# A change to a kernel

A Trainium2 kernel in Tile for eight cores. Each change is traced through the code before it is run; then its result is given, and at the end why.

## The inputs

From the reference program:

~~~python
D_MODEL = 1024
BATCH = 1
SEQ = 2048
DEPTH = 2
CHUNK = 64
PLE_DIM = 256
N_A = DEPTH // 2
N_B = DEPTH - N_A
POOL_WINDOWS = (2, 4, 8, 16)
N_POOL_GROUPS = len(POOL_WINDOWS)
POOL_GROUP_DIM = D_MODEL // N_POOL_GROUPS
POOL_WMAX = max(POOL_WINDOWS)
SB_HEADS = 16
SB_HEAD_DIM = D_MODEL // SB_HEADS
SB_SCALE = SB_HEAD_DIM ** -0.5
Q_BLOCK = 128
EPS = 1e-6
kernel_name = "yoco_pool_stickbreaking_hybrid"
_drawn_inputs = setup_float32
def setup_float32(seed: int = 0) -> dict:
    key = jax.random.key(0)
    ks = jax.random.split(key, 20)
    D, C = D_MODEL, POOL_GROUP_DIM
    f32 = jnp.float32
    def nrm(k, shape, fan_in, gain=1.0):
        return jax.random.normal(k, shape, f32) * (gain * fan_in ** -0.5)
    def gain(k, shape):
        return 1.0 + 0.05 * jax.random.normal(k, shape, f32)
    return {
        "x": jax.random.normal(ks[0], (BATCH, SEQ, D), f32),
        "p": jax.random.normal(ks[1], (DEPTH, BATCH, SEQ, PLE_DIM), f32),
        "a_norm": gain(ks[2], (N_A, D)),
        "a_w_in": nrm(ks[3], (N_A, D, 2 * D), D),
        "a_w_group": nrm(ks[4], (N_A, N_POOL_GROUPS, C, C), C),
        "a_scale": gain(ks[5], (N_A, D)),
        "a_w_out": nrm(ks[6], (N_A, D, D), D, 0.5),
        "kv_norm": gain(ks[7], (D,)),
        "w_kv": nrm(ks[8], (D, 2 * D), D),
        "k_norm": gain(ks[9], (SB_HEAD_DIM,)),
        "b_norm": gain(ks[10], (N_B, D)),
        "b_w_in": nrm(ks[11], (N_B, D, 2 * D), D),
        "b_q_norm": gain(ks[12], (N_B, SB_HEAD_DIM)),
        "b_w_out": nrm(ks[13], (N_B, D, D), D, 0.5),
        "ple_w": nrm(ks[14], (DEPTH, PLE_DIM, D), PLE_DIM, 0.5),
        "ple_gate_w": nrm(ks[15], (DEPTH, D, D), D),
    }
def setup_float32(seed=0):
    import zlib
    import numpy as np
    out = dict(_drawn_inputs(seed))
    spreads = {}
    factors = {'a_norm': 3.169,
     'a_scale': 4.426,
     'kv_norm': 6.002,
     'k_norm': 8.0,
     'b_norm': 5.954,
     'b_q_norm': 8.0}
    for name, (base, spread) in spreads.items():
        noise = np.random.default_rng([zlib.crc32(name.encode()), seed]).standard_normal(out[name].shape)
        drawn = base * np.exp(spread * noise) if base else spread * noise
        out[name] = __import__('jax').numpy.asarray(drawn.astype(out[name].dtype))
    for name, factor in factors.items():
        out[name] = (out[name] * factor).astype(out[name].dtype)
    return out
def setup_inputs():
    return {k: jnp.asarray(v).astype(jnp.bfloat16) for k, v in setup_float32(0).items()}
~~~

## The kernel

This version passes the check below.

~~~python
import numpy as np
import ml_dtypes
import concourse.bass as bass
import concourse.tile as tile
from concourse import mybir
from contextlib import ExitStack
F32 = mybir.dt.float32
BF16 = mybir.dt.bfloat16
F16 = mybir.dt.float16
I32 = mybir.dt.int32
ACT = mybir.ActivationFunctionType
ALU = mybir.AluOpType
AX = mybir.AxisListType
PSUM = bass.MemoryType.PSUM
D = 1024
KT = 8
EPS = 1e-6
NC = 8
GROUPS = [list(range(8))]
WINDOWS = (2, 4, 8, 16)
def input_shard_spec() -> dict[str, tuple]:
    return {}
SEG = 64
ORD = (0, 4, 1, 5, 2, 6, 3, 7)
def _band_tables():
    t = np.arange(128)[None, :]
    s = np.arange(128)[:, None]
    k = np.arange(16)[:, None]
    th = np.arange(16)[None, :]
    def one(first, segs):
        size = 128 // segs
        main = np.zeros((128, 4, 128), np.float32)
        halo = np.zeros((32, 4, segs, 16), np.float32)
        out = np.zeros((128, 640), np.float32)
        for g, w in enumerate(WINDOWS):
            cnt = np.minimum(t + 1, w) if first else np.full_like(t, w)
            main[:, g] = np.where((s <= t) & (s > t - w) & (s // size == t // size), 1.0 / cnt, 0.0) - (s == t)
            if not first:
                for x in range(segs):
                    lo = 16 * (x + 2 - segs)
                    halo[lo:lo + 16, g, x] = np.where(k - 16 > th - w, 1.0 / w, 0.0)
        out[:, 0:512] = main.reshape(128, 512)
        out[:32, 512:512 + 64 * segs] = halo.reshape(32, 64 * segs)
        return out
    return np.concatenate([one(c == 0, 1) for c in range(NC)] + [one(False, 2)], axis=0)
def _const_table():
    ident = np.eye(128, dtype=np.float32)
    flip = ident[::-1].copy()
    swap = np.roll(ident, SEG, axis=0)
    flip64 = flip @ swap
    p = np.arange(128)[:, None]
    c = np.arange(128)[None, :]
    mask = np.where(c <= p, -1e30, 0.0)
    step = np.where(p == c + 1, 1.0, 0.0) - ident
    ones = np.where(p == 0, 1.0, 0.0) + 0.0 * c
    edge = np.where((p == 0) & (c == 127), 1.0, 0.0)
    bf = np.concatenate([mask, swap @ mask, ident], axis=1).astype(ml_dtypes.bfloat16).view(np.uint16)
    hf = np.concatenate([ident, flip, flip64, swap, step, ones, edge, swap @ step, swap @ ones, swap @ edge],
                        axis=1).astype(np.float16).view(np.uint16)
    return np.concatenate([bf, hf], axis=1).view(ml_dtypes.bfloat16)
def kernel(tc: tile.TileContext, ins: dict, outs: list) -> None:
    nc = tc.nc
    out = outs[0]
    bands_d = nc.inline_tensor(_band_tables().astype(np.float16), name="bands")
    const_d = nc.inline_tensor(_const_table(), name="consts")
    pid = nc.sync.partition_id()
    outer, stage_a = ExitStack(), ExitStack()
    def pool(es, name, bufs, **kw):
        return es.enter_context(tc.tile_pool(name=name, bufs=bufs, **kw))
    cp = pool(outer, "const", 1)
    kp = pool(outer, "keep", 1)
    sp = pool(outer, "small", 2)
    b1p = pool(outer, "b1", 2)
    bk = pool(outer, "b1keep", 1)
    psB = pool(outer, "psB", 2, space=PSUM)
    wa = pool(stage_a, "wA", 1)
    aa = pool(stage_a, "actA", 1)
    psA = pool(stage_a, "psA", 3, space=PSUM)
    consts = cp.tile([128, 13 * 128], BF16, name="consts_sb")
    nc.scalar.dma_start(out=consts[:, 256:512], in_=const_d[:, 256:512])
    ident = consts[:, 256:384]
    masks = [consts[:, 128 * n:128 * n + 128] for n in range(2)]
    (ident16, flip16, flip64, swap16, step16, ones16, edge16, step16s, ones16s, edge16s) = [
        consts[:, 128 * n:128 * n + 128].bitcast(F16) for n in range(3, 13)]
    band_sb = [cp.tile([128, 640], F16, name=f"band{h}") for h in range(2)]
    grow = cp.tile([32, 128], BF16, name="grow")
    hrow = cp.tile([2, 128], BF16, name="hrow")
    for n, src in enumerate([ins["a_norm"][0, :], ins["a_scale"][0, :], ins["b_norm"][0, :], ins["kv_norm"][:]]):
        nc.scalar.dma_start(out=grow[8 * n:8 * n + 8, :], in_=src.rearrange("(kt p) -> kt p", p=128))
    x_sb = [aa.tile([128, D], BF16, name=f"x{h}") for h in range(2)]
    xh_sb = [aa.tile([128, D], BF16, name=f"xo{h}", tag=f"sg{h}") for h in range(2)]
    warm = cp.tile([128, 1], F32, name="warm")
    nc.vector.memset(warm[:], 0.0)
    nc.scalar.activation(warm[:], warm[:], ACT.Sigmoid)
    for h in range(2):
        for q in range(1, 4):
            nc.gpsimd.memset(xh_sb[h][32 * q:32 * q + 32, :], 0.0)
    def rows(dst, src, h):
        if h == 0:
            nc.sync.dma_start(out=dst[:, :], in_=src[bass.ds(pid * 128, 128), :])
        else:
            for x in range(2):
                nc.sync.dma_start(out=dst[64 * x:64 * x + 64, :], in_=src[bass.ds(pid * 64 + 1024 + 512 * x, 64), :])
    def load_x(h):
        rows(x_sb[h], ins["x"][0], h)
        if h == 0:
            prev = (pid + 15) % 16
            nc.sync.dma_start(out=xh_sb[h][0:32, :], in_=ins["x"][0, bass.ds(prev * 128 + 96, 32), :])
        else:
            for x in range(2):
                nc.sync.dma_start(out=xh_sb[h][16 * x:16 * x + 16, :],
                                  in_=ins["x"][0, bass.ds(pid * 64 + 1008 + 512 * x, 16), :])
    def load_w(p_, src, cols, name, splits=1, after=None):
        w = p_.tile([128, src.shape[0] // 128, cols], BF16, tag=name, name=name)
        v = src.rearrange("(kt p) n -> p kt n", p=128)
        step = cols // splits
        for s in range(splits):
            ld = nc.sync.dma_start(out=w[:, :, s * step:(s + 1) * step], in_=v[:, :, s * step:(s + 1) * step])
            if after is not None:
                tc.add_manual_dep(ld.ins, after.ins.name,
                                  mybir.DependencyInfo(mybir.DependencyClass.Sync, mybir.DependencyReason.DATA),
                                  reason="load behind the exchange")
        return w
    load_x(0)
    nc.sync.dma_start(out=band_sb[0][:], in_=bands_d[bass.ds(pid * 128, 128), :])
    w_in = wa.tile([128, KT, 2048], BF16, name="w_in")
    w_in_v = ins["a_w_in"][0].rearrange("(kt p) n -> p kt n", p=128)
    for s in range(4):
        nc.sync.dma_start(out=w_in[:, :, s * 512:(s + 1) * 512], in_=w_in_v[:, :, s * 512:(s + 1) * 512])
        if s == 0:
            load_x(1)
            nc.sync.dma_start(out=band_sb[1][:], in_=bands_d[1024:1152, :])
    w_grp = wa.tile([128, 4, 2, 256], BF16, name="w_grp")
    nc.sync.dma_start(out=w_grp[:], in_=ins["a_w_group"][0].rearrange("g (ct p) d -> p g ct d", p=128))
    w_out = load_w(wa, ins["a_w_out"][0], D, "w_out", 2)
    p_sb = []
    for h in range(2):
        pt = aa.tile([128, 256], BF16, name=f"p0{h}")
        rows(pt, ins["p"][0, 0], h)
        p_sb.append(pt)
    for n, src in enumerate([ins["k_norm"].rearrange("(o h p) -> o h p", o=1, h=1),
                             ins["b_q_norm"].rearrange("o (h p) -> o h p", h=1)]):
        nc.sync.dma_start(out=hrow[n:n + 1, :].rearrange("o (h p) -> o h p", h=2), in_=src.to_broadcast([1, 2, 64]))
    ple0 = load_w(wa, ins["ple_w"][0], D, "ple0")
    gate0 = load_w(wa, ins["ple_gate_w"][0], D, "gate0", 2)
    nc.sync.dma_start(out=consts[:, 512:], in_=const_d[:, 512:])
    nc.sync.dma_start(out=consts[:, 0:256], in_=const_d[:, 0:256])
    w4r = bk.tile([128, KT, 512], BF16, name="w4r", tag="kv")
    w4 = kp.tile([128, KT, 512], F16, name="w4")
    for n, (src, off) in enumerate([
        (ins["b_w_in"][0], 0), (ins["w_kv"], 0), (ins["w_kv"], 1024), (ins["b_w_in"][0], 1024),
    ]):
        v = src.rearrange("(kt p) n -> p kt n", p=128)
        nc.sync.dma_start(out=w4r[:, :, n * 128:(n + 1) * 128], in_=v[:, :, bass.ds(pid * 128 + off, 128)])
    ple1 = load_w(kp, ins["ple_w"][1], D, "ple1")
    p1_sb = []
    for h in range(2):
        pt = kp.tile([128, 256], BF16, name=f"p1{h}")
        rows(pt, ins["p"][1, 0], h)
        p1_sb.append(pt)
    zeros = cp.tile([128, 1], F32, name="zeros")
    nc.gpsimd.memset(zeros[:], 0.0)
    gps0 = psA.tile([128, 1024], BF16, tag="d0", name="gT")
    nc.tensor.transpose(gps0[:, 0:32], grow[:], ident[0:32, 0:32])
    gains = cp.tile([128, 32], F32, name="gains")
    nc.vector.tensor_copy(gains[:], gps0[:, 0:32])
    a_norm, a_scale = gains[:, 0:8], gains[:, 8:16]
    def rsqrt(ss, n, inv, tag):
        v = sp.tile([128, n], F32, name="rs_v", tag=f"{tag}v")
        nc.vector.tensor_scalar(v[:], ss, inv, EPS, op0=ALU.mult, op1=ALU.add)
        y = sp.tile([128, n], I32, name="rs_y", tag=f"{tag}y")
        nc.vector.tensor_scalar(y[:], v[:].bitcast(I32), -0.5, float(0x5F3759DF), op0=ALU.mult, op1=ALU.add)
        yf = y[:].bitcast(F32)
        t = sp.tile([128, n], F32, name="rs_t", tag=f"{tag}t")
        for _ in range(2):
            nc.vector.scalar_tensor_tensor(t[:], yf, -0.5, v[:], op0=ALU.mult, op1=ALU.mult)
            nc.vector.tensor_tensor(t[:], t[:], yf, op=ALU.mult)
            nc.vector.scalar_tensor_tensor(yf, t[:], 1.5, yf, op0=ALU.add, op1=ALU.mult)
        return yf
    def transposes(src, perm, dst_ps, n=KT):
        for kt in range(n):
            nc.tensor.transpose(dst_ps[:, kt * 128:(kt + 1) * 128], src[:, kt * 128:(kt + 1) * 128], perm)
    class Stream:
        def __init__(self, act, ps, sfx):
            self.act, self.ps, self.sfx = act, ps, sfx
            self.n = 0
        def sb(self, shape, dtype, tag, name=None):
            self.n += 1
            return self.act.tile(shape, dtype, tag=f"{tag}{self.sfx}", name=f"{name or tag}{self.sfx}_{self.n}")
        def d(self, dtype=F32):
            self.n += 1
            return self.ps.tile([128, 512 if dtype == F32 else 1024], dtype, tag=f"d{self.sfx}",
                                name=f"d{self.sfx}_{self.n}")
    def phase_a(h, S):
        stat = cp.tile([128, 2], F32, name=f"statA{h}")
        nc.vector.memset(stat[:], 1.0)
        junk = S.sb([128, D], BF16, "xab")
        junk2 = S.sb([128, D], BF16, "hn")
        nc.vector.tensor_tensor_reduce(junk[:], x_sb[h][:], x_sb[h][:], 1.0, 0.0, ALU.mult, ALU.add, stat[:, 0:1])
        nc.scalar.activation(junk2[0:32, :], xh_sb[h][0:32, :], ACT.Square, accum_out=stat[0:32, 1:2])
        rA = rsqrt(stat[:], 2, 1.0 / D, f"rA{h}")
        segs = 1 + h
        hw = 640 + 64 * segs
        bs = S.sb([128, 768], F16, "xs")
        nc.vector.tensor_scalar(bs[:, 0:512], band_sb[h][:, 0:512], rA[:, 0:1], None, op0=ALU.mult)
        nc.vector.tensor_scalar(bs[:, 640:hw], band_sb[h][:, 512:hw - 128], rA[:, 1:2], None, op0=ALU.mult)
        nc.vector.tensor_scalar(bs[:, 512:640], ident16, rA[:, 0:1], None, op0=ALU.mult)
        yield "stat"
        hpT = S.sb([128, KT, 512], F16, "hpT")
        for kt in range(KT):
            ps = S.d()
            nc.tensor.matmul(ps[:], lhsT=x_sb[h][:, kt * 128:(kt + 1) * 128], rhs=bs[:, 0:512],
                             start=True, stop=False, skip_group_check=True)
            nc.tensor.matmul(ps[:].rearrange("p (g t) -> p g t", g=4 * segs)[:, :, 0:16],
                             lhsT=xh_sb[h][:, kt * 128:(kt + 1) * 128],
                             rhs=bs[:, 640:hw].rearrange("p (g t) -> p g t", g=4 * segs),
                             start=False, stop=True, skip_group_check=True)
            if kt % 2:
                nc.scalar.activation(hpT[:, kt, :], ps[:], ACT.Copy, scale=a_norm[:, kt:kt + 1])
            else:
                nc.vector.tensor_scalar(hpT[:, kt, :], ps[:], a_norm[:, kt:kt + 1], None, op0=ALU.mult)
        yield "pool"
        hT = S.sb([128, KT, 128], F16, "hT")
        for q in range(2):
            tps = S.d()
            for kt in range(4 * q, 4 * q + 4):
                nc.tensor.matmul(tps[:, (kt % 4) * 128:(kt % 4) * 128 + 128], lhsT=x_sb[h][:, kt * 128:(kt + 1) * 128],
                                 rhs=bs[:, 512:640], start=True, stop=True)
            nc.vector.tensor_tensor(hT[:, 4 * q:4 * q + 4, :], tps[:].rearrange("p (a b) -> p a b", a=4),
                                    a_norm[:, 4 * q:4 * q + 4].unsqueeze(2).to_broadcast([128, 4, 128]), op=ALU.mult)
        yield "h"
        pooT = S.sb([128, KT, 128], F16, "pooT")
        for half in range(2):
            ps = S.d()
            for c in range(4):
                ct = half * 4 + c
                for kt in range(KT):
                    nc.tensor.matmul(ps[:, c * 128:(c + 1) * 128], lhsT=w_in[:, kt, ct * 128:(ct + 1) * 128],
                                     rhs=hpT[:, kt, (ct // 2) * 128:(ct // 2 + 1) * 128],
                                     start=kt == 0, stop=kt == KT - 1)
            nc.scalar.copy(pooT[:, half * 4:half * 4 + 4, :].rearrange("p a b -> p (a b)"), ps[:])
            yield f"u{half}"
        zs = S.sb([128, KT, 128], F16, "zs")
        for half in range(2):
            ps = S.d()
            for c in range(4):
                ct = half * 4 + c
                for kt in range(KT):
                    nc.tensor.matmul(ps[:, c * 128:(c + 1) * 128],
                                     lhsT=w_in[:, kt, 1024 + ct * 128:1024 + (ct + 1) * 128],
                                     rhs=hT[:, kt, :], start=kt == 0, stop=kt == KT - 1)
            zsl = zs[:, half * 4:half * 4 + 4, :]
            nc.scalar.activation(zsl.rearrange("p a b -> p (a b)"), ps[:], ACT.Sigmoid)
            for c in range(4):
                ct = half * 4 + c
                nc.vector.scalar_tensor_tensor(zs[:, ct, :], ps[:, c * 128:(c + 1) * 128],
                                               a_scale[:, ct:ct + 1], zs[:, ct, :], op0=ALU.mult, op1=ALU.mult)
            yield f"z{half}"
        yT = S.sb([128, KT, 128], F16, "hT")
        for half in range(2):
            ps = S.d()
            for c in range(4):
                dt_ = half * 4 + c
                g, dd = dt_ // 2, dt_ % 2
                for ct in range(2):
                    nc.tensor.matmul(ps[:, c * 128:(c + 1) * 128], lhsT=w_grp[:, g, ct, dd * 128:(dd + 1) * 128],
                                     rhs=pooT[:, 2 * g + ct, :], start=ct == 0, stop=ct == 1)
            nc.vector.tensor_tensor(yT[:, half * 4:half * 4 + 4, :].rearrange("p a b -> p (a b)"), ps[:],
                                    zs[:, half * 4:half * 4 + 4, :].rearrange("p a b -> p (a b)"), op=ALU.mult)
        yield "g"
        xa = S.sb([128, D], F32, "xa")
        xab = S.sb([128, D], BF16, "xab")
        for n in range(2):
            sl = slice(n * 512, (n + 1) * 512)
            ps = S.d()
            for kt in range(KT):
                nc.tensor.matmul(ps[:], lhsT=yT[:, kt, :], rhs=w_out[:, kt, sl], start=kt == 0, stop=kt == KT - 1)
            nc.vector.tensor_tensor(xa[:, sl], ps[:], x_sb[h][:, sl], op=ALU.add)
            nc.scalar.copy(xab[:, sl], xa[:, sl])
            yield f"o{n}"
        pps = S.d(BF16)
        transposes(p_sb[h], ident, pps, 2)
        pT = S.sb([128, 2, 128], BF16, "pT")
        nc.scalar.copy(pT[:].rearrange("p a b -> p (a b)"), pps[:, 0:256])
        tps = S.d(BF16)
        transposes(xab, ident, tps)
        xaT = S.sb([128, KT, 128], BF16, "pooT")
        flat = xaT[:].rearrange("p a b -> p (a b)")
        nc.vector.tensor_copy(flat[:, 0:512], tps[:, 0:512])
        nc.scalar.copy(flat[:, 512:1024], tps[:, 512:1024])
        yield "t"
        x1 = x1s[h] = kp.tile([128, D], F32, name=f"x1{h}")
        st = sp.tile([128, 2], F32, name=f"st{h}", tag=f"st{h}")
        junk = S.sb([128, D], BF16, "xab")
        for n in range(2):
            sl = slice(n * 512, (n + 1) * 512)
            gps = S.d()
            for kt in range(KT):
                nc.tensor.matmul(gps[:], lhsT=xaT[:, kt, :], rhs=gate0[:, kt, sl], start=kt == 0, stop=kt == KT - 1)
            sg = S.sb([128, 512], F32, "sg")
            nc.scalar.activation(sg[:], gps[:], ACT.Sigmoid)
            lps = S.d()
            for kt in range(2):
                nc.tensor.matmul(lps[:], lhsT=pT[:, kt, :], rhs=ple0[:, kt, sl], start=kt == 0, stop=kt == 1)
            nc.vector.tensor_tensor(sg[:], lps[:], sg[:], op=ALU.mult)
            nc.vector.tensor_tensor(x1[:, sl], xa[:, sl], sg[:], op=ALU.add)
            nc.scalar.activation(junk[:, sl], x1[:, sl], ACT.Square, accum_out=st[:, n:n + 1])
            yield f"G{n}"
        nc.vector.tensor_tensor(st[:, 0:1], st[:, 0:1], st[:, 1:2], op=ALU.add)
        r1 = rsqrt(st[:, 0:1], 1, 1.0 / D, f"r1{h}")
        yield "r"
        xn = S.sb([128, D], F16, "hn")
        tps = S.d(F16)
        xs = xss[h] = kp.tile([128, D], F16, name=f"xs{h}")
        for n in range(2):
            nc.vector.tensor_scalar(xn[:, n * 512:(n + 1) * 512], x1[:, n * 512:(n + 1) * 512], r1[:, 0:1], None,
                                    op0=ALU.mult)
        yield "n"
        for n in range(2):
            sl = slice(n * 512, (n + 1) * 512)
            transposes(xn[:, sl], flip16, tps[:, sl], 4)
            (nc.scalar.copy, nc.vector.tensor_copy)[n](xs[:, sl], tps[:, sl])
        yield "x"
    def exchange(dst, src, pattern, kind):
        with tc.collective(replica_groups=GROUPS, shared_outs=[dst], sems=1) as cc:
            (recv,) = cc.sems
            inc = cc.remote_dma_broadcast_einops(dst, src, remote_sem=recv, **{kind: pattern})
            cc.wait_inc(recv, inc, acquire=[dst], expected_ns=6500)
    for n in range(4):
        for kt in range(KT):
            gi = 16 if n in (0, 3) else 24
            nc.gpsimd.tensor_scalar(w4[:, kt, n * 128:(n + 1) * 128], w4r[:, kt, n * 128:(n + 1) * 128],
                                    gains[:, gi + kt:gi + kt + 1], 1.0, op0=ALU.mult, op1=ALU.mult)
    kvz = bk.tile([128, 3, 16, 128], F16, name="kv", tag="kv")
    kT, vv, zz = kvz[:, 0], kvz[:, 1], kvz[:, 2]
    qp = bk.tile([128, 16, 2, 128], F16, name="qp")
    qkn = [bk.tile([128, 2, 3, 128], F16, name=f"qkn{n}") for n in range(2)]
    for n in range(2):
        nc.gpsimd.memset(qkn[n][:], 0.0)
    xall = [kp.tile([128, 8, D], F16, name="xall0", tag="xall0"), None]
    x1s, xss = [None, None], [None, None]
    def rsqrt_ops(eng, ss, n, inv, tag):
        v = sp.tile([128, n], F32, name="rs_v", tag=f"{tag}v")
        y = sp.tile([128, n], I32, name="rs_y", tag=f"{tag}y")
        t = sp.tile([128, n], F32, name="rs_t", tag=f"{tag}t")
        yf = y[:].bitcast(F32)
        ops = [
            lambda: eng.tensor_scalar(v[:], ss, inv, EPS, op0=ALU.mult, op1=ALU.add),
            lambda: eng.tensor_scalar(y[:], v[:].bitcast(I32), -0.5, float(0x5F3759DF), op0=ALU.mult, op1=ALU.add),
        ]
        if eng is nc.gpsimd:
            ops.append(lambda: eng.tensor_scalar(v[:], v[:], -0.5, None, op0=ALU.mult))
        for _ in range(2):
            if eng is nc.gpsimd:
                ops += [
                    lambda: eng.tensor_tensor(t[:], yf, yf, op=ALU.mult),
                    lambda: eng.tensor_tensor(t[:], t[:], v[:], op=ALU.mult),
                    lambda: eng.tensor_scalar(t[:], t[:], 1.5, None, op0=ALU.add),
                    lambda: eng.tensor_tensor(yf, t[:], yf, op=ALU.mult),
                ]
            else:
                ops += [
                    lambda: eng.scalar_tensor_tensor(t[:], yf, -0.5, v[:], op0=ALU.mult, op1=ALU.mult),
                    lambda: eng.tensor_tensor(t[:], t[:], yf, op=ALU.mult),
                    lambda: eng.scalar_tensor_tensor(yf, t[:], 1.5, yf, op0=ALU.add, op1=ALU.mult),
                ]
        return ops, yf
    class B1:
        def __init__(self, g):
            self.g = g
            self.raw = b1p.tile([128, 2, 256], F32, name=f"raw{g}", tag="raw")
            self.sq = b1p.tile([128, 2, 256], F32, name=f"sq{g}", tag="sq", bufs=1)
            self.ps, self.sgz = [None, None], [None, None]
        def mm(self, a, part):
            i = 2 * self.g + a
            if part == 0:
                self.ps[a] = psB.tile([128, 512], F32, tag="d", name=f"b{self.g}{a}")
            for kt in range(4 * part, 4 * part + 4):
                if i < 8:
                    lhsT = xall[0][:, i, kt * 128:(kt + 1) * 128]
                else:
                    lhsT = self.rows[a][:, kt * 128:(kt + 1) * 128]
                self.last = nc.tensor.matmul(self.ps[a][:], lhsT=lhsT,
                                             rhs=w4[:, kt, :], start=kt == 0, stop=kt == KT - 1)
        def pack(self, a):
            i = 2 * self.g + a
            r, c = 2 * (i % 4), 64 if i < 12 else 0
            self.rows = getattr(self, "rows", {})
            self.rows[a] = pa.tile([128, D], F16, name=f"rows{i}", tag="rows", bufs=2)
            nc.gpsimd.tensor_copy(self.rows[a][:].rearrange("p (k r c) -> p k r c", k=KT, r=2),
                                  xall[1][:, r:r + 2, :].rearrange("p r (k c) -> p k r c", k=KT)[:, :, :, c:c + 64])
        def evac(self, a, eng):
            ps, slot = self.ps[a], 15 - 2 * self.g - a
            nc.scalar.copy(self.raw[:, a, :], ps[:, 0:256])
            if eng is nc.vector:
                nc.scalar.activation(self.sq[:, a, :], ps[:, 0:256], ACT.Square)
            nc.scalar.copy(kvz[:, 1:3, slot, :], ps[:, 256:512].rearrange("p (b c) -> p b c", b=2))
            self.sgz[a] = b1p.tile([128, 128], F32, name=f"sgz{self.g}{a}", tag="sgz")
            nc.scalar.activation(self.sgz[a][:], ps[:, 384:512], ACT.Sigmoid)
        def spread(self, a, eng):
            slot, raw = 15 - 2 * self.g - a, self.raw[:, a, :]
            if eng is not nc.vector:
                eng.tensor_tensor(self.sq[:, a, :], raw, raw, op=ALU.mult)
            (nc.gpsimd if self.g > 2 else eng).tensor_tensor(zz[:, slot, :], zz[:, slot, :], self.sgz[a][:], op=ALU.mult)
        def chain(self, eng):
            ssum = sp.tile([128, 8], F32, name=f"ssum{self.g}", tag="ssum")
            ops, rr = rsqrt_ops(eng, ssum[:], 8, 1.0 / 64, "rq")
            self.rr = rr.rearrange("p (a g) -> p a g", a=2)
            return [lambda: nc.vector.tensor_reduce(ssum[:], self.sq[:].rearrange("p a (g d) -> p (a g) d", d=64),
                                                    axis=AX.X, op=ALU.add)] + ops
        def norm(self, eng):
            qk = qkn[self.g % 2]
            for a in range(2):
                flat = qk[:, a].rearrange("p b c -> p (b c)")
                eng.tensor_tensor(
                    flat.rearrange("p (g d) -> p g d", d=64)[:, 0:4:3, :],
                    self.raw[:, a, 0:128].rearrange("p (g d) -> p g d", d=64),
                    self.rr[:, a, 0:2].unsqueeze(2).to_broadcast([128, 2, 64]), op=ALU.mult)
                eng.tensor_tensor(
                    qk[:, a, 2, :].rearrange("p (g d) -> p g d", d=64),
                    self.raw[:, a, 128:256].rearrange("p (g d) -> p g d", d=64),
                    self.rr[:, a, 2:4].unsqueeze(2).to_broadcast([128, 2, 64]), op=ALU.mult)
        def transpose(self):
            self.tps = psB.tile([128, 1024], F16, tag="d", name=f"bt{self.g}")
            for a in range(2):
                for w in range(3):
                    nc.tensor.transpose(self.tps[:, (a * 4 + w) * 128:(a * 4 + w + 1) * 128],
                                        qkn[self.g % 2][:, a, w, :], swap16 if w == 2 and self.g > 3 else ident16)
        def diff(self):
            self.dps = psT.tile([128, 512], F32, tag="t", name=f"dv{self.g}")
            for a in range(2):
                slot, o = 15 - 2 * self.g - a, self.dps[:, (1 - a) * 128:(2 - a) * 128]
                nc.tensor.matmul(o, lhsT=step16 if slot > 7 else step16s, rhs=vv[:, slot, :], start=a == 0, stop=slot == 15,
                                 skip_group_check=True)
                if slot < 15:
                    nc.tensor.matmul(o, lhsT=edge16 if slot > 6 else edge16s, rhs=vv[:, slot + 1, :], start=False, stop=True,
                                     skip_group_check=True)
        def keep_diff(self):
            lo = 14 - 2 * self.g
            nc.scalar.copy(dv[:, lo:lo + 2, :].rearrange("p a b -> p (a b)"), self.dps[:, 0:256])
        def place(self):
            t4 = self.tps[:].rearrange("p (a w t) -> p a w t", a=2, w=4)
            for a in range(2):
                slot = 15 - 2 * self.g - a
                nc.scalar.copy(qp[:, slot], t4[:, a, 0:2, :])
                self.placed = nc.scalar.activation(kT[:, slot, :], t4[:, a, 2, :], ACT.Copy, scale=gqk[:])
        def project_now(self):
            for a in range(2):
                self.mm(a, 0)
                self.mm(a, 1)
                self.evac(a, nc.vector)
                self.spread(a, nc.vector)
            self.finish_now(False)
        def finish_now(self, spread=True):
            if spread:
                for a in range(2):
                    self.spread(a, nc.vector)
            for op in self.chain(nc.vector):
                op()
            self.norm(nc.vector)
    S0, S1 = Stream(aa, psA, "0"), Stream(aa, psA, "1")
    hg = cp.tile([128, 2], F32, name="hg")
    gqk = cp.tile([128, 1], F32, name="gqk")
    streams = [phase_a(0, S0), phase_a(1, S1)]
    def run(h, names):
        for name in names.split():
            got = next(streams[h])
            assert got == name, (got, name)
    run(0, "stat pool h u0 u1 z0 z1 g o0 o1 t G0 G1 r n x")
    hps = psB.tile([128, 1024], BF16, tag="d", name="hT_")
    nc.tensor.transpose(hps[:, 0:2], hrow[:], ident[0:2, 0:2])
    nc.vector.tensor_copy(hg[:], hps[:, 0:2])
    nc.vector.tensor_tensor(gqk[:], hg[:, 0:1], hg[:, 1:2], op=ALU.mult)
    exchange(xall[0][:], xss[0][:], "R p f -> S p R f", "repeat")
    run(1, "stat pool h u0 u1 z0 z1 g o0 o1 t G0 G1")
    b1s = [B1(0)]
    b1s[0].project_now()
    with tc.issue_after(b1s[0].last.ins):
        run(1, "r n x")
    xs1 = xss[1]
    stage_a.close()
    rt = dict(reuse_waits="tile")
    bp = pool(outer, "B", 1, **rt)
    pP = pool(outer, "attP", 5, **rt)
    pa = pool(outer, "att", 4, **rt)
    pk = pool(outer, "keeps", 7, **rt)
    fp = pool(outer, "fin", 1, **rt)
    psT = pool(outer, "psT", 2, space=PSUM, **rt)
    psO = pool(outer, "psO", 2, space=PSUM, **rt)
    psL = pool(outer, "psL", 2, space=PSUM, **rt)
    xall[1] = bp.tile([128, 8, D], F16, name="xall1", tag="xall1")
    exchange(xall[1][:], xs1[:], "R p f -> S p R f", "repeat")
    dv = bp.tile([128, 16, 128], F16, name="dv")
    ysends = [bp.tile([128, 8, n], F16, name=f"ys{h}") for h, n in enumerate((128, 64, 64))]
    yrecvs = [bp.tile([128, 8, n], F16, name=f"yr{h}") for h, n in enumerate((128, 64, 64))]
    x1hl = [kp.tile([128, D], BF16, name=f"x1hl{n}", tag=f"xs{n}") for n in range(2)]
    class Final:
        def __init__(self, h):
            self.h = h
            self.pl = fp.tile([128, D], F32, name=f"pl{h}", tag=f"pl{h}")
            self.xb = fp.tile([128, D], F32, name=f"xb{h}", tag="xb")
            self.xab = fp.tile([128, D], BF16, name=f"xab{h}", tag="xab")
            self.xaT = fp.tile([128, KT, 128], BF16, name=f"xaT{h}", tag="xaT")
            self.pT = fp.tile([128, 256], BF16, name=f"pT{h}", tag="pT")
            self.res = [fp.tile([128, 512], BF16, name=f"res{h}{n}", tag=f"res{n}") for n in range(2)]
            self.ps = {}
        def embed(self):
            tps = psT.tile([128, 1024], BF16, tag="t", name="pt")
            transposes(p1_sb[self.h], ident, tps, 2)
            nc.scalar.copy(self.pT[:], tps[:, 0:256])
        def ple(self, n):
            ps = psB.tile([128, 512], F32, tag="d", name=f"ple{self.h}{n}")
            for kt in range(2):
                nc.tensor.matmul(ps[:], lhsT=self.pT[:, kt * 128:(kt + 1) * 128], rhs=ple1[:, kt, n * 512:(n + 1) * 512],
                                 start=kt == 0, stop=kt == 1)
            nc.scalar.copy(self.pl[:, n * 512:(n + 1) * 512], ps[:])
        def mm(self, what, n, k0, k1):
            if k0 == 0:
                self.ps[what, n] = psB.tile([128, 512], F32, tag="d", name=f"{what}{self.h}{n}")
            ps = self.ps[what, n]
            for kt in range(k0, k1):
                if what == "bo":
                    lhsT, rhs = yrecvs[self.h][:, kt, :], b_out
                else:
                    lhsT, rhs = self.xaT[:, kt, :], gate1
                nc.tensor.matmul(ps[:], lhsT=lhsT, rhs=rhs[:, kt, n * 512:(n + 1) * 512],
                                 start=kt == 0, stop=kt == KT - 1)
        def resid(self, n):
            sl = slice(n * 512, (n + 1) * 512)
            nc.vector.tensor_tensor(self.xb[:, sl], self.ps["bo", n][:], x1s[self.h][:, sl], op=ALU.add)
            nc.gpsimd.tensor_copy(self.xab[:, sl], self.xb[:, sl])
        def turn(self, n):
            tps = psT.tile([128, 1024], BF16, tag="t", name="xt")
            transposes(self.xab[:, n * 512:(n + 1) * 512], ident, tps, 4)
            nc.scalar.copy(self.xaT[:, 4 * n:4 * n + 4, :].rearrange("p a b -> p (a b)"), tps[:, 0:512])
        def close(self, n):
            sl = slice(n * 512, (n + 1) * 512)
            eng = nc.gpsimd
            sg = fp.tile([128, 512], F32, name=f"sg{self.h}{n}", tag=f"sg{n}")
            nc.scalar.activation(sg[:], self.ps["gt", n][:], ACT.Sigmoid)
            eng.tensor_tensor(sg[:], self.pl[:, sl], sg[:], op=ALU.mult)
            eng.tensor_tensor(self.res[n][:], self.xb[:, sl], sg[:], op=ALU.add)
        def gather(self):
            h = self.h
            every = kp.tile([128, 2, 8, 512], BF16, name=f"every{h}", tag="xall0")
            ev = [every[:, n] for n in range(2)]
            with tc.collective(replica_groups=GROUPS, shared_outs=[every[:]], sems=2) as cc:
                incs = [cc.remote_dma_broadcast_einops(ev[n], self.res[n][:], remote_sem=cc.sems[n],
                                                       repeat="R p f -> S p R f") for n in range(2)]
                for n in range(2):
                    cc.wait_inc(cc.sems[n], incs[n], acquire=[ev[n]], expected_ns=4000)
            for n in range(2):
                nc.sync.dma_start(out=out[0, h * 1024:(h + 1) * 1024, n * 512:(n + 1) * 512]
                                  .rearrange("(r p) f -> p r f", p=128), in_=ev[n])
    class FinalT:
        def __init__(self, x):
            self.x = x
            self.pl = fp.tile([128, 512], F32, name=f"plT{x}", tag="plT")
            self.xaT = fp.tile([128, D], BF16, name=f"xaTT{x}", tag="xab")[:, 0:512].rearrange("p (a b) -> p a b", a=8)
            self.sg = fp.tile([128, 512], F32, name=f"sgT{x}", tag="sg0")
            self.resT = fp.tile([128, KT, 128], BF16, name=f"resT{x}", tag="xaT")[:, 0:4, :].rearrange(
                "p a (b c) -> p (a b) c", b=2)
            self.rs = fp.tile([128, 2, 256], BF16, name=f"rs{x}", tag="rs")
        def group(self, ps, q, lhs, rhs, start, stop):
            c = ORD[q] * 128
            for n, (w, r) in enumerate(zip(lhs, rhs)):
                nc.tensor.matmul(ps[:, q * 64:q * 64 + 64], lhsT=w[:, c:c + 128], rhs=r, start=start and n == 0,
                                 stop=stop and n == len(lhs) - 1, skip_group_check=True)
        def pre_ple(self):
            ps = psB.tile([128, 512], F32, tag="d", name=f"plT{self.x}_")
            lo = 64 * self.x
            for q in range(8):
                self.group(ps, q, [ple1[:, kt, :] for kt in range(2)],
                           [pT1[:, kt * 128 + lo:kt * 128 + lo + 64] for kt in range(2)], q == 0, True)
            nc.scalar.copy(self.pl[:], ps[:])
        def pre_x(self):
            self.xps = psB.tile([128, 512], F32, tag="d", name=f"xps{self.x}")
            sel = ident[:, 64 * self.x:64 * self.x + 64]
            for q in range(8):
                self.group(self.xps, q, [w[:] for w in x1hl], [sel, sel], q == 0, False)
        def bout(self, q0, q1):
            yr = yrecvs[1 + self.x]
            for q in range(q0, q1):
                self.group(self.xps, q, [b_out[:, kt, :] for kt in range(KT)], [yr[:, kt, :] for kt in range(KT)],
                           False, True)
        def xT(self, half, copy):
            copy(self.xaT[:, 4 * half:4 * half + 4, :].rearrange("p a b -> p (a b)"),
                 self.xps[:, 256 * half:256 * half + 256])
        def gt(self, q0, q1, k0, k1):
            if q0 == 0 and k0 == 0:
                self.gps = psB.tile([128, 512], F32, tag="d", name=f"gps{self.x}")
            for q in range(q0, q1):
                self.group(self.gps, q, [gate1[:, ORD[k], :] for k in range(k0, k1)],
                           [self.xaT[:, k, :] for k in range(k0, k1)], q == 0 and k0 == 0, k1 == KT)
        def sig(self, half):
            sl = slice(256 * half, 256 * half + 256)
            nc.scalar.activation(self.sg[:, sl], self.gps[:, sl], ACT.Sigmoid)
        def close(self, half, eng):
            sl = slice(256 * half, 256 * half + 256)
            eng.tensor_tensor(self.sg[:, sl], self.pl[:, sl], self.sg[:, sl], op=ALU.mult)
            nc.vector.tensor_tensor(self.resT[:, 4 * half:4 * half + 4, :].rearrange("p a b -> p (a b)"),
                                    self.xps[:, sl], self.sg[:, sl], op=ALU.add)
        def outT(self, half):
            tps = psT.tile([128, 1024], BF16, tag="t", name="ot")
            for m in range(2):
                q = 4 * half + 2 * m
                nc.tensor.transpose(tps[:, m * 128:m * 128 + 128],
                                    self.resT[:, q:q + 2, :].rearrange("p a b -> p (a b)"), ident)
            nc.scalar.copy(self.rs[:, half, :], tps[:, 0:256])
        def gather(self):
            base = 1024 + 512 * self.x
            every = kp.tile([128, 2, 8, 256], BF16, name=f"everyT{self.x}", tag="xall0")
            with tc.collective(replica_groups=GROUPS, shared_outs=[every[:]], sems=2) as cc:
                incs = [cc.remote_dma_broadcast_einops(every[:, n], self.rs[:, n, :], remote_sem=cc.sems[n],
                                                       repeat="R p f -> S p R f") for n in range(2)]
                for n in range(2):
                    cc.wait_inc(cc.sems[n], incs[n], acquire=[every[:, n]], expected_ns=2500)
            for n in range(2):
                for nh in range(2):
                    c = nh * 512 + n * 256
                    (nc.sync, (nc.sync, nc.scalar)[self.x])[nh].dma_start(
                        out=out[0, base:base + 512, c:c + 256].rearrange("(r p) f -> p r f", p=64),
                        in_=every[64 * nh:64 * nh + 64, n])
    def split(n, most):
        k = -(-n // most)
        return [n // k + (1 if x < n % k else 0) for x in range(k)]
    class Tile16:
        def __init__(self, i):
            self.i, self.slot, self.nblk = i, 15 - i, i + 1
            self.P, self.ops = [None, None], None
            self.aT = {}
        def logits(self, hd, b0, nb):
            if b0 == 0:
                self.P[hd] = pP.tile([128, 2048], F16, name=f"P{self.i}{hd}", tag="P")
            w, sl = nb * 128, self.slot + b0
            l = psL.tile([128, 512], F32, tag="l", name="l")
            nc.tensor.matmul(l[:, 0:w], lhsT=qp[:, self.slot, hd, :],
                             rhs=kT[:, sl:sl + nb, :].rearrange("p a b -> p (a b)"),
                             start=True, stop=b0 > 0, skip_group_check=True)
            if b0 == 0:
                nc.tensor.matmul(l[:, 0:128], lhsT=ident, rhs=masks[self.i // 8], start=False, stop=True, skip_group_check=True)
            keep = pk.tile([128, 512], F32, tag="keep", name="keep")
            nc.scalar.activation(keep[:, 0:w], l[:, 0:w], ACT.Sigmoid, scale=-0.125)
            return keep
        def scan(self, hd, b0, nb, l):
            w, p0, P = nb * 128, b0 * 128, self.P[hd]
            nc.vector.tensor_tensor_scan(P[:, p0:p0 + w], l[:, 0:w], zeros[:].to_broadcast([128, w]),
                                         1.0 if b0 == 0 else P[:, p0 - 1:p0], op0=ALU.mult, op1=ALU.add)
        def flip(self, hd, done, n):
            tps = psT.tile([128, 1024], F16, tag="t", name="t")
            P, c0 = self.P[hd], done * 128
            for b in range(n):
                nc.tensor.transpose(tps[:, b * 128:(b + 1) * 128], P[:, c0 + b * 128:c0 + (b + 1) * 128], ident16)
            aT = pa.tile([128, 1024], F16, name=f"aT{self.i}{hd}{done}", tag="aT")
            nc.scalar.copy(aT[:, 0:n * 128], tps[:, 0:n * 128])
            self.aT[hd, done] = aT
        def pv(self, hd, done, n):
            if self.ops is None:
                self.ops = psO.tile([128, 128], F32, tag="o", name=f"o{self.i}")[:]
                nc.tensor.matmul(self.ops, lhsT=ones16 if self.i < 8 else ones16s, rhs=vv[:, self.slot, :], start=True, stop=False,
                                 skip_group_check=True)
            aT = self.aT[hd, done]
            for b in range(n):
                nc.tensor.matmul(self.ops[:, hd * 64:hd * 64 + 64], lhsT=aT[:, b * 128:(b + 1) * 128],
                                 rhs=dv[:, self.slot + done + b, hd * 64:hd * 64 + 64],
                                 start=False, stop=done + b == self.nblk - 1, skip_group_check=True)
        def gate(self):
            self.yrow = pa.tile([128, 128], F16, name=f"yrow{self.i}", tag="yrow")
            nc.vector.tensor_tensor(self.yrow[:], self.ops, zz[:, self.slot, :], op=ALU.mult)
        def turn(self):
            self.ty = psT.tile([128, 1024], F16, tag="t", name="ty")
            nc.tensor.transpose(self.ty[:, 0:128], self.yrow[:], flip16 if self.i < 8 else flip64)
        def send(self):
            if self.i < 8:
                nc.scalar.copy(ysends[0][:, self.i, :], self.ty[:, 0:128])
            else:
                r = 2 * (self.i % 4)
                nc.scalar.copy(ysends[self.i // 4 - 1][:, r:r + 2, :].rearrange("p a b -> p (a b)"), self.ty[:, 0:128])
    pieces, start_of = [], {}
    for i in range(16):
        start_of[i] = len(pieces)
        tile_i, parts, done, b0 = Tile16(i), split(i + 1, 4), 0, 0
        for x, nb in enumerate(parts):
            b0 += nb
            end = (done, b0 - done) if x % 2 or x == len(parts) - 1 or i == 15 else None
            for hd in range(2):
                pieces.append((tile_i, hd, b0 - nb, nb, end))
            done = b0 if end else done
    N = len(pieces)
    at = {}
    def later(k, fn, *args):
        at.setdefault(k, []).append((fn, args))
    def place_b1(g, steps, chain0, per, t_step):
        box, eng = [], nc.vector if g < 5 else nc.gpsimd
        def start():
            box.append(B1(g))
            b1s.append(box[0])
        def quarter(x):
            box[0].mm(x // 2, x % 2)
        early = steps[0] - (5 if g > 3 else 0)
        later(early, start)
        if g > 3:
            later(early, lambda: box[0].pack(0))
            later(early + 2, lambda: box[0].pack(1))
        for x, k in enumerate(steps):
            later(k, quarter, x)
            if x % 2:
                later(k + 1, lambda a: box[0].evac(a, eng), x // 2)
                later(k + 2, lambda a: box[0].spread(a, eng), x // 2)
        ops = []
        def chain_step(first):
            if first:
                ops.extend(box[0].chain(eng))
            for _ in range(per if eng is nc.vector else 9):
                if ops:
                    ops.pop(0)()
        k = chain0
        for x in range(0, 9, per if eng is nc.vector else 5):
            later(k, chain_step, x == 0)
            k += 1
        later(k, lambda: box[0].norm(nc.gpsimd))
        later(t_step, lambda: box[0].transpose())
        later(t_step, lambda: box[0].diff())
        later(t_step + 1, lambda: box[0].place())
        later(t_step, lambda: box[0].keep_diff())
    for g in range(1, 3):
        b1s.append(B1(g))
        b1s[g].project_now()
        b1s[g - 1].transpose()
        b1s[g - 1].place()
        b1s[g - 1].diff()
        b1s[g - 1].keep_diff()
    b_out = load_w(bp, ins["b_w_out"][0], D, "b_out", after=b1s[1].placed)
    gate1 = load_w(bp, ins["ple_gate_w"][1], D, "gate1", after=b1s[1].placed)
    later(3, lambda: b1s[2].transpose())
    later(3, lambda: b1s[2].diff())
    later(4, lambda: b1s[2].place())
    later(3, lambda: b1s[2].keep_diff())
    place_b1(3, [0, 1, 2, 4], 6, 3, 11)
    place_b1(4, [5, 6, 7, 8], 11, 2, 18)
    place_b1(5, [10, 12, 14, 16], 20, 1, 28)
    place_b1(6, [20, 22, 24, 26], 31, 1, 38)
    place_b1(7, [29, 31, 33, 35], 44, 1, 54)
    def split_x1():
        nc.gpsimd.tensor_copy(x1hl[0][:], x1s[1][:])
        nc.gpsimd.tensor_tensor(x1hl[1][:], x1s[1][:], x1hl[0][:], op=ALU.subtract)
    def embed():
        tps = psT.tile([128, 1024], BF16, tag="t", name="pt")
        transposes(p1_sb[1], ident, tps, 2)
        nc.scalar.copy(pT1[:], tps[:, 0:256])
    def turn_y(x):
        exchange(yrecvs[x][:], ysends[x][:], "R p S f -> S p R f", "rearrange")
    pT1 = bp.tile([128, 256], BF16, name="pT1")
    later(3, split_x1)
    later(33, embed)
    later(start_of[8] + 9, turn_y, 0)
    later(start_of[12] + 6, turn_y, 1)
    later(N + 5, turn_y, 2)
    fin0 = Final(0)
    k = 36
    for fn in [lambda: fin0.embed(), lambda: fin0.ple(0), lambda: fin0.ple(1)]:
        later(k, fn)
        k += 1
    for n in range(2):
        for q in range(4):
            later(k, fin0.mm, "bo", n, 2 * q, 2 * q + 2)
            k += 1
        later(k + 3, fin0.resid, n)
    for n in range(2):
        later(k + 4, fin0.turn, n)
        k += 1
    for n in range(2):
        for q in range(4):
            later(k + 3, fin0.mm, "gt", n, 2 * q, 2 * q + 2)
            k += 1
        later(k + 3, fin0.close, n)
    later(k + 4, fin0.gather)
    f = FinalT(0)
    k += 1
    later(k, f.pre_ple)
    later(k + 1, f.pre_x)
    for x in range(4):
        later(k + 2 + x, f.bout, 2 * x, 2 * x + 2)
    later(k + 4, f.xT, 0, nc.scalar.copy)
    later(k + 6, f.xT, 1, nc.scalar.copy)
    for x in range(4):
        later(k + 7 + x, f.gt, 2 * x, 2 * x + 2, 0, 8)
    later(k + 12, f.sig, 0)
    later(k + 13, f.sig, 1)
    later(k + 16, f.close, 0, nc.vector)
    later(k + 16, f.close, 1, nc.vector)
    later(k + 17, f.outT, 0)
    later(k + 17, f.outT, 1)
    later(k + 17, f.gather)
    last = FinalT(1)
    later(N + 1, last.pre_ple)
    later(N + 2, last.pre_x)
    k = N + 5
    later(k, last.bout, 0, 8)
    later(k, last.xT, 0, nc.scalar.copy)
    later(k, last.xT, 1, nc.vector.tensor_copy)
    later(k, last.gt, 0, 8, 0, 4)
    later(k, last.gt, 0, 4, 4, 8)
    later(k, last.sig, 0)
    later(k, last.close, 0, nc.vector)
    later(k, last.gt, 4, 8, 4, 8)
    later(k, last.sig, 1)
    later(k, last.outT, 0)
    later(k, last.close, 1, nc.vector)
    later(k, last.outT, 1)
    later(k, last.gather)
    with tc.manual_schedule(engines={mybir.EngineType.PE, mybir.EngineType.Activation, mybir.EngineType.DVE,
                                     mybir.EngineType.Pool}):
        ls = {}
        ahead = 0
        for k in range(-2, N + 12):
            while ahead < min(N, k + 3 + min(4, max(0, k // 8))):
                t, hd, b0, nb, _ = pieces[ahead]
                ls[ahead] = t.logits(hd, b0, nb)
                ahead += 1
            if 0 <= k < N:
                t, hd, b0, nb, end = pieces[k]
                t.scan(hd, b0, nb, ls.pop(k))
                if end is not None:
                    later(k + 1, t.flip, hd, *end)
                    later(k + 3, t.pv, hd, *end)
                    if hd == 1 and sum(end) == t.nblk:
                        g = k + {7: 7, 11: 5, 14: 6, 15: 4}.get(t.i, (5, 7, 9, 9)[t.i // 4])
                        later(g, t.gate)
                        later(g + 1, t.turn)
                        later(g + 1, t.send)
            for fn, args in at.pop(k, []):
                fn(*args)
        assert not at, at
    outer.close()
~~~

## The check

Each version is built for the chip and then run in the instruction-level simulator with its race detector on. The run must end, and the outputs must be finite and agree with the reference within bounds. A version can fail by a data race, a semaphore race, a deadlock, NaN or inf, wrong values, a read of memory that it has not written, or a refusal by the build. The simulator fills memory that was never written with NaN and refuses most reads of bytes that still belong to an earlier tile. Tile gives a tile its slot at its first write; tiles of one tag take their slots in the order in which the code first writes them, while other ready work may be reordered; a deadlock over slots is found when the kernel is built.

## Change 1, to the kernel above

~~~diff
--- before.py
+++ after.py
@@ -754,7 +754,7 @@
     later(3, split_x1)
     later(33, embed)
     later(start_of[8] + 9, turn_y, 0)
-    later(start_of[12] + 6, turn_y, 1)
+    later(start_of[12] + 5, turn_y, 1)
     later(N + 5, turn_y, 2)
     fin0 = Final(0)
     k = 36
@@ -825,7 +825,7 @@
                     later(k + 1, t.flip, hd, *end)
                     later(k + 3, t.pv, hd, *end)
                     if hd == 1 and sum(end) == t.nblk:
-                        g = k + {7: 7, 11: 5, 14: 6, 15: 4}.get(t.i, (5, 7, 9, 9)[t.i // 4])
+                        g = k + {7: 7, 11: 4, 14: 6, 15: 4}.get(t.i, (5, 7, 9, 9)[t.i // 4])
                         later(g, t.gate)
                         later(g + 1, t.turn)
                         later(g + 1, t.send)
~~~

### Trace

1. Hunk by hunk.
   - Hunk 1: `later(start_of[12] + 5, turn_y, 1)` moves the exchange of `ysends[1]` into `yrecvs[1]` one step earlier, with the collective's single semaphore.
   - Hunk 2: the entry for tile 11 becomes `11: 4`, which moves its `gate`, `turn` and `send` one step earlier. These touch the psO tile "o", `yrow`, a psT tile "t" and `ysends[1]`.

2. Step numbers. Each tile gives `2 * len(split(i + 1, 4))` pieces: 2 each for tiles 0-3 (8), 4 each for 4-7 (16), 6 each for 8-11 (24), 8 each for 12-15 (32). So `start_of[8]` is 24, `start_of[12]` is 48 and N is 80. The exchange moves from step 54 to 53. Tile 11 owns pieces 42..47, and its last piece with `hd == 1` is k = 47. Its gate moves from 52 to 51, and its turn and send move from 53 to 52.

3. Does the exchange still follow every writer of `ysends[1]`? `send` writes `ysends[self.i // 4 - 1]` at r = 2*(i % 4), so tiles 8..11 fill rows 0-1, 2-3, 4-5 and 6-7. Tile 8 ends at k = 29 with delay 9: gate 38, send 39. Tile 9 ends at 35: send 45. Tile 10 ends at 41: gate 50, send 51. Tile 11: send 52. All eight rows are written in code before step 53. The order inside one step matters, because `turn_y` is registered before the loop and would run ahead of a send registered at k = 47 for the same step. Steps 52 and 53 differ, so that trap is not sprung.

4. Does the gate of tile 11 now precede its last accumulation? `split(12, 4)` is [4, 4, 4]. Ends exist at x = 1 as (0, 8) and at x = 2 as (8, 4). The calls `later(k + 3, t.pv, hd, *end)` put pv at 47 and 48 for pieces 44 and 45, and at 49 and 50 for pieces 46 and 47. The gate at 51 comes one step after the last pv, at 50. The tile dependency on `self.ops` makes VectorE wait for the matmul, so the bank is not read while TensorE writes it.

5. Are the gate's other operands ready? `zz[:, 4]` belongs to B1(5), a = 1. Its evac is at 17 and its spread at 18, far ahead of 51. The `dv` and `vv` slots that pv reads are unaffected by the move.

6. Slot order of psO, two buffers. Tile 10 gates at 50 and tile 11 opens "o" at 47, after tile 9's gate at 44. Tile 12 has parts [4, 3, 3, 3], its first end is at piece 50, so it opens "o" at 53, after tile 10's gate at 50. No tile is opened before the code has released an earlier one. The earlier gate only releases sooner.

7. Could the new place of `turn` jam psT, two buffers? At step 52 the list holds fin0.turn(1), a `gt` quarter, tile 11's turn and send, then the flip of piece 51. (Fin0: embed at 36, "bo" quarters 39..46, turns at 51 and 52, "gt" from 52.) Each of these psT users issues its ScalarE copy before the next user allocates: `turn` in Final copies inside, `flip` copies inside, and tile 11's turn and send are adjacent entries. The B1(7) diff and keep_diff stay at 54. Every wait points to an earlier instruction in code order, so no cycle forms.

8. `yrow` has four buffers under its tag; the gates run in tile order 8, 9, 10, 11, each followed by its turn one step later. Step 51 holds tile 10's turn and tile 11's gate on separate `yrow` tiles.

9. Consumers of `yrecvs[1]`. FinalT(0): fin0.gather falls at 61, pre_ple at 58, pre_x at 59, and bout at 60..63. The exchange at 53 precedes them in code and `acquire=[dst]` carries the wait. The source and destination tiles have unique names in `bp`, and `turn_y(0)` at 33 and `turn_y(2)` at 85 use other tiles. `exchange` opens its own collective with `sems=1`.

10. Weighing. Both hunks shift producer and exchange together by one step, so their gap stays at one step. The riskiest new access is the VectorE read of tile 11's PSUM accumulator at 51; it is closed by the last pv at `k + 3` = 50. No operand, shape or allocation changed. The forecast is that this version passes.

Verdict before the run: it passes the check (chance of passing: 95 in 100).

### Result

The version passed the check.

## Why change 1 passed

A near version read memory that it had not written, or went out of bounds:

~~~text
concourse.bass_interp.WorkerFailure: Worker process crashed during simulation: 1 (exit code 1), 3 (exit code 1)
Worker 1 raised RuntimeError: Attempt to read data for sbuf tensor ys1_1008 (id: 100) accessed memory that's potentially conflicting with
- w_in_149 (line 126, id: 16)
(The other workers' errors are in this exception's `raised`, and on stderr.)
~~~

From that version to this one:

~~~diff
--- before.py
+++ after.py
@@ -755,5 +755,5 @@
     later(33, embed)
     later(start_of[8] + 9, turn_y, 0)
-    later(start_of[12] + 4, turn_y, 1)
+    later(start_of[12] + 5, turn_y, 1)
     later(N + 5, turn_y, 2)
     fin0 = Final(0)
@@ -826,5 +826,5 @@
                     later(k + 3, t.pv, hd, *end)
                     if hd == 1 and sum(end) == t.nblk:
-                        g = k + {7: 7, 11: 5, 14: 6, 15: 4}.get(t.i, (5, 7, 9, 9)[t.i // 4])
+                        g = k + {7: 7, 11: 4, 14: 6, 15: 4}.get(t.i, (5, 7, 9, 9)[t.i // 4])
                         later(g, t.gate)
                         later(g + 1, t.turn)
~~~

The place that could most easily have broken is the order of `send` for tile 11 against `turn_y(1)`, which broadcasts all of `ysends[1]`. `Tile16.send` fills rows `r:r + 2` with r = 2 * (i % 4), so tile 11 supplies rows 6 and 7, the last two.

In this version `start_of[12] + 5` is step 53. Tile 11's last piece is 47 and its delay is 4, so its gate is at 51 and its turn and send at 52. Tiles 8, 9 and 10 send at 39, 45 and 51. All eight rows are written before the exchange is issued.

In the near version the exchange stood at 52, while delay 5 put the gate at 52 and the send at 53. Rows 6 and 7 had not been written. The message names `ys1_1008` and `w_in_149`: the read reached bytes still belonging to the stage A weight tile. It gives no row, but rows 6 and 7 are the only ones that the code had not yet written at step 52.

Starting from the near version, both lines are needed. The `turn_y` calls are registered before the loop, so within one step they run ahead of a send. By the code's order, either line of that diff alone leaves exchange and send in one step (53 or 52) with the exchange first; neither was run. The rule comes from the code's order and the message.

On a chip. No chip run of this version is shown, and a pass in the simulator leaves that open.

The trace in hindsight. The forecast was right, and step 3 decided it: it listed the sends at 39, 45, 51 and 52 against the exchange at 53, and noted that a `turn_y` in the same step as a send would run first. That is the margin the near version lost, with its send at 53 after its exchange at 52.

The recount agrees: 80 pieces, `start_of[12]` 48, the last pv of tile 11 at 50 and its gate at 51.

Step 10 called the PSUM read at 51 the riskiest access; the near run failed at the send-to-exchange order instead, which step 3 had closed. Here both have a margin of one step: pv at 50 before the gate at 51, and send at 52 before the exchange at 53. The pass also settles the slot doubts of steps 6 and 7. No step rested on left-out lines.

To carry over. When a step-indexed schedule moves a broadcast or the last writer of its source tile, compute both step numbers and, where they are equal, check the order in which the calls were registered.
